# A change to a kernel

A Trainium2 kernel in Tile for eight cores. Each change is traced through the code before it is run; then its result is given, and at the end why.

## The inputs

From the reference program:

~~~python
D_MODEL = 1024
BATCH = 1
SEQ = 2048
DEPTH = 1
GRID_W = 64
CTX_LEN = 256
POOL_WIDTH = 512
POOL_WINDOWS = (2, 4, 8, 16)
POOL_GROUPS = len(POOL_WINDOWS)
POOL_GROUP_DIM = POOL_WIDTH // POOL_GROUPS
MLSTM_HEADS = 4
QK_HEAD_DIM = 64
V_HEAD_DIM = 128
QK_WIDTH = MLSTM_HEADS * QK_HEAD_DIM
MLSTM_WIDTH = MLSTM_HEADS * V_HEAD_DIM
N_GATES = 4 * MLSTM_HEADS
MIX_WIDTH = POOL_WIDTH + MLSTM_WIDTH
IN_WIDTH = POOL_WIDTH + 2 * QK_WIDTH + 2 * MLSTM_WIDTH + N_GATES
CONV_W = 3
CHUNK = 64
D_FF = -(-8 * D_MODEL // (3 * 256)) * 256
EPS = 1e-6
kernel_name = 'hybrid_pool_mlstm_dit_block'
_drawn_inputs = setup_float32
def setup_float32(seed: int = 0) -> dict:
    key = jax.random.key(0)
    ks = jax.random.split(key, 20)
    f32 = jnp.float32
    nrm = lambda k, shape, s: jax.random.normal(k, shape, f32) * s
    gate_i = nrm(ks[7], (DEPTH, 2 * MLSTM_HEADS), 0.1)
    gate_f = 3.0 + 3.0 * jax.random.uniform(ks[8], (DEPTH, 2 * MLSTM_HEADS), f32)
    return {
        'x': nrm(ks[0], (BATCH, SEQ, D_MODEL), 1.0),
        'c': nrm(ks[1], (BATCH, D_MODEL), 1.0),
        'ctx': nrm(ks[2], (BATCH, CTX_LEN, D_MODEL), 1.0),
        'c_ctx': nrm(ks[3], (D_MODEL,), 1.0),
        'w_ada': nrm(ks[4], (DEPTH, D_MODEL, 6 * D_MODEL), D_MODEL ** -0.5),
        'b_ada': nrm(ks[5], (DEPTH, 6 * D_MODEL), 0.02),
        'norm1': 1.0 + nrm(ks[6], (DEPTH, D_MODEL), 0.02),
        'w_in': nrm(ks[9], (DEPTH, D_MODEL, IN_WIDTH), D_MODEL ** -0.5),
        'conv_qk': nrm(ks[10], (DEPTH, CONV_W, 2 * QK_WIDTH), CONV_W ** -0.5),
        'gate_bias': jnp.concatenate([gate_i, gate_f], axis=-1),
        'pool_w': nrm(ks[11], (DEPTH, POOL_GROUPS, POOL_GROUP_DIM, POOL_GROUP_DIM), POOL_GROUP_DIM ** -0.5),
        'pool_scale': 1.0 + nrm(ks[12], (DEPTH, POOL_WIDTH), 0.02),
        'head_norm': 1.0 + nrm(ks[13], (DEPTH, MLSTM_WIDTH), 0.02),
        'w_out': nrm(ks[14], (DEPTH, MIX_WIDTH, D_MODEL), MIX_WIDTH ** -0.5),
        'norm2': 1.0 + nrm(ks[15], (DEPTH, D_MODEL), 0.02),
        'w_up': nrm(ks[16], (DEPTH, D_MODEL, 2 * D_FF), D_MODEL ** -0.5),
        'w_down': nrm(ks[17], (DEPTH, D_FF, D_MODEL), D_FF ** -0.5),
        'norm_f': 1.0 + nrm(ks[18], (D_MODEL,), 0.02),
    }
def setup_float32(seed=0):
    import zlib
    import numpy as np
    out = dict(_drawn_inputs(seed))
    spreads = {}
    factors = {'ctx': 22.919,
     'c_ctx': 11.539,
     'norm1': 5.38,
     'pool_scale': 6.681,
     'head_norm': 64.0,
     'norm2': 14.811,
     'norm_f': 8.294}
    for name, (base, spread) in spreads.items():
        noise = np.random.default_rng([zlib.crc32(name.encode()), seed]).standard_normal(out[name].shape)
        drawn = base * np.exp(spread * noise) if base else spread * noise
        out[name] = __import__('jax').numpy.asarray(drawn.astype(out[name].dtype))
    for name, factor in factors.items():
        out[name] = (out[name] * factor).astype(out[name].dtype)
    return out
def setup_inputs():
    return {k: jnp.asarray(v).astype(jnp.bfloat16) for k, v in setup_float32(0).items()}
~~~

## The kernel

This version passes the check below. Parts that the changes do not touch are left out, as marked.

~~~python
import numpy as np
import ml_dtypes
import concourse.bass as bass
from concourse import mybir
from concourse.libnrt import ArmIdentity, PhysicalAddress, get_dma_mask_from_physical
F32 = mybir.dt.float32
BF = mybir.dt.bfloat16
AF = mybir.ActivationFunctionType
OP = mybir.AluOpType
AX = mybir.AxisListType
GROUPS = [list(range(8))]
EPS = 1e-6
# ... lines 13 to 17 left out
def _const_bf():
# ... lines 19 to 22 left out
    mb = np.where(s >= t, 0.0, 1.0e30)
# ... lines 24 to 68 left out
def kernel(tc, ins, outs):
    nc = tc.nc
    x, c, ctx, c_ctx = ins["x"], ins["c"], ins["ctx"], ins["c_ctx"]
    out = outs[0]
    wada = ins["w_ada"]
    pid = nc.partition_id()
# ... lines 75 to 78 left out
    LN8 = float(np.log(8.0))
    pers = tc.tile_pool(name="pers", bufs=1)
    wk_pool = tc.tile_pool(name="work", bufs=3)
    ps = tc.tile_pool(name="ps", bufs=6, space=bass.MemoryType.PSUM)
    mopool = tc.tile_pool(name="mo", bufs=2, space=bass.MemoryType.PSUM)
    wpool = tc.tile_pool(name="wup", bufs=1)
    with pers as P, wk_pool as W, ps as PS, mopool as MO, wpool as WP, \
            tc.manual_schedule(engines={mybir.EngineType.PE, mybir.EngineType.Activation, mybir.EngineType.DVE,
                                     mybir.EngineType.Pool}):
        def bank(shape=(128, 512), dt=F32):
            return PS.tile(list(shape), dt, tag="bank", name="bank")
        def mobank(shape=(128, 512), dt=F32):
            return MO.tile(list(shape), dt, tag="mo", name="mo")
        def rstd(ss, n, w, bias):
            r = W.tile([128, 8], F32, name="rstd")
            nc.scalar.activation(r[:, 0:w], ss, AF.Ln, scale=1.0 / n, bias=bias)
            nc.scalar.activation(r[:, 0:w], r[:, 0:w], AF.Exp, scale=-0.5)
            return r
        early = tc.tile_pool(name="early", bufs=1)
        with early as E:
# ... lines 99 to 103 left out
            ident, mask_f, mask_b = cbf[:, 0:128], cbf[:, 128:256], cbf[:, 256:384]
            xt = P.tile([128, 2, 1024], BF, name="xt")
            xt_src = x[0, bass.ds(pid * 256, 256), :].rearrange("(t p) d -> p t d", p=128)
            for t in range(2):
# ... lines 108 to 120 stand in the diff
            r0 = 0
            for src, n in rsrc:
                nc.gpsimd.dma_start(rows[r0:r0 + n, :], src.rearrange("(a b) -> a b", b=128))
                r0 += n
            nc.gpsimd.dma_start(rows[72:84, :], ins["conv_qk"][0].rearrange("j (a b) -> (j a) b", b=128))
            tab = P.tile([128, 96], F32, name="tab")
            nc.sync.dma_start(tab[:], tab_d[bass.ds(pid * 128, 128), :])
            win_src = ins["w_in"][0].rearrange("(k p) f -> p k f", p=128)
            def load_cols(tile, c0, n, step):
                for a in range(0, 8, step):
                    nc.sync.dma_start(tile[:, a:a + step], win_src[:, a:a + step, c0:c0 + n])
            wg = E.tile([128, 8, 16], BF, name="wg")
# ... lines 133 to 143 stand in the diff
            nc.sync.dma_start(cf[:], cf_d[:, :])
            id32 = cf[:]
            wv = E.tile([128, 8, 512], BF, name="wv", tag="V")
            load_cols(wv, 1024, 512, 1)
# ... lines 148 to 151 left out
            wa2_src = wada[0, :, bass.ds(pid * 512 + 2048, 512)].rearrange("(k p) f -> p k f", p=128)
# ... lines 153 to 156 left out
            wq = E.tile([128, 8, 256], BF, name="wq", tag="Q")
            load_cols(wq, 512, 256, 2)
# ... lines 159 to 172 left out
            wup = []
# ... lines 174 to 182 left out
            wz = W.tile([128, 512], BF, name="to", bufs=2)
# ... lines 184 to 189 left out
            epst = P.tile([128, 1], F32, name="epst")
# ... lines 191 to 201 left out
            mb = [E.tile([64, 2, 256], F32, name=f"mb{s}") for s in range(2)]
            ends = [E.tile([64, 2], F32, name=f"ends{s}") for s in range(2)]
# ... lines 204 to 208 left out
            vxc = E.tile([128, 2, 129], BF, name="vxc")
# ... lines 210 to 240 left out
            nc.scalar.copy(m1s[:], m1[:].rearrange("p a b -> p (a b)"))
            m1all = E.tile([128, 8, 4], F32, name="m1all")
            with tc.collective(replica_groups=GROUPS, shared_outs=[m1all[:]], sems=1) as cc:
                (rs,) = cc.sems
                inc = cc.remote_dma_broadcast_einops(m1all[:], m1s[:], remote_sem=rs, repeat="R p f -> S p R f")
                cc.wait_inc(rs, inc, acquire=[m1all[:]])
            tr_tile(txs, xn, 1)
            rp = bank((128, 100), BF)
            nc.tensor.transpose(rp[:, 84:100], xh[:], ident[0:16, 0:16])
            nc.tensor.transpose(rp[:, 0:84], rows[:], ident[0:84, 0:84])
            jh = W.tile([16, 128], BF, name="jh", bufs=1)
            sh = E.tile([16, 3], F32, name="sh")
            nc.scalar.activation(jh[:], xh[:], AF.Square, accum_out=sh[:, 2:3])
            par = P.tile([128, 100], F32, name="par")
            nc.vector.tensor_copy(par[:], rp[:])
# ... lines 256 to 262 stand in the diff
            convh = P.tile([128, 12], F32, name="convh")
            nc.vector.tensor_scalar(convh[:], par[:, 72:84], 0.5, None, OP.mult)
            for ty in range(2):
# ... lines 266 to 271 left out
            nc.gpsimd.memset(vxc[:, :, 128:129], 1.0)
            nc.gpsimd.memset(ones_bf[:], 1.0)
            md1 = E.tile([128, 16, 2], F32, name="md1")
            nc.vector.tensor_tensor(md1[:], m1all[:].rearrange("p r (f v) -> p (r f) v", v=2),
                                    badaT[:, 0:16].unsqueeze(2).to_broadcast([128, 16, 2]), OP.add)
            A1 = E.tile([128, 8, 2], F32, name="A1")
            nc.vector.scalar_tensor_tensor(A1[:], md1[:, 8:16, :], 1.0, n1T.unsqueeze(2).to_broadcast([128, 8, 2]), OP.add, OP.mult)
            B1 = md1[:, 0:8, :]
            hx = E.tile([128, 8, 258], BF, name="hx")
            hc = E.tile([128, 8, 256], BF, name="hc")
            def evac_h(txs_, dst, off, v, ks=range(8)):
                for k in ks:
                    src = txs_[k // 4][:, k % 4].rearrange("p a b -> p (a b)")
                    if k >= 4:
                        nc.scalar.activation(dst[:, k, off:off + 256], src, AF.Identity,
                                             scale=A1[:, k, v:v + 1], bias=B1[:, k, v:v + 1])
                    else:
                        nc.vector.tensor_scalar(dst[:, k, off:off + 256], src,
                                                A1[:, k, v:v + 1], B1[:, k, v:v + 1], OP.mult, OP.add)
            evac_h(txs, hx, 1, 0)
            ssc = E.tile([128, 2], F32, name="ssc")
# ... lines 293 to 298 stand in the diff
            nc.vector.tensor_tensor(hh[:], hh[:], A1[:, :, 0:1].to_broadcast([128, 8, 2]), OP.mult)
# ... lines 300 to 307 stand in the diff
                G = mobank((128, 256))
                for i, k in enumerate((0, 4, 1, 5, 2, 6, 3, 7)):
                    nc.tensor.matmul(G[:], wgp[:, k, :], hx[:, k, 1:257] if s == 0 else hc[:, k, :],
# ... lines 311 to 313 left out
            def gate_lf(G):
                F = G[0:64, :]
                sp = W.tile([64, 256], F32, name="sp", bufs=1)
                lf = W.tile([64, 256], F32, name="lf", bufs=1)
                nc.scalar.activation(sp[:], F, AF.Abs)
                nc.scalar.activation(sp[:], sp[:], AF.Exp, scale=-1.0)
                nc.scalar.activation(sp[:], sp[:], AF.Ln, bias=1.0)
                nc.vector.scalar_tensor_tensor(lf[:], F, 0.0, sp[:], OP.min, OP.subtract)
                return lf
            def gate_scan(s, G, lf, between=lambda: None):
                m_ = mb[s]
                for p0 in (0, 32):
                    if p0:
                        between()
                    def od(v):
# ... lines 329 to 335 stand in the diff
                    nc.vector.tensor_copy(ends[s][p0:p0 + 4, :], m_[p0:p0 + 4, :, e])
                nul = W.tile([64, 1], F32, name="nul")
# ... lines 338 to 344 stand in the diff
                n = len(rows_)
                cps = bank((128, 2 * n, 64))
                for i, src in enumerate(rows_):
                    for tt in range(2):
                        nc.tensor.transpose(cps[:, 2 * i + tt, :], src[:, tt * 128:(tt + 1) * 128], id32)
                cols = E.tile([128, 2 * n, 2, 4], F32, name=name)
                nc.vector.tensor_copy(cols[:], cps[:].rearrange("p s (d e) -> p s d e", d=2)[:, :, :, 0:4])
                return cols[:].rearrange("p s d h -> p s (d h)")
            kT = E.tile([128, 2, 256], BF, name="kT")
            qT = E.tile([128, 2, 256], BF, name="qT")
            kcT = E.tile([128, 256], BF, name="kcT")
            def mm_qk(w, pr):
                pq = bank((128, 258))
                for k in range(8):
                    nc.tensor.matmul(pq[:], w[:, k, pr * 128:pr * 128 + 128], hx[:, k, :], start=(k == 0), stop=(k == 7))
                return pq
            def conv_mid(pq, w1, w, halo):
                t3 = W.tile([128, 256], F32, name="t3", bufs=2)
                nc.scalar.activation(t3[:], pq[:, 1:257] if halo else pq[:, 0:256], AF.Copy, scale=w1)
                return t3
            def conv_rest(t3, pq, w0, w2, halo):
                if halo:
                    nc.vector.scalar_tensor_tensor(t3[:], pq[:, 0:256], w0, t3[:], OP.mult, OP.add)
                    nc.vector.scalar_tensor_tensor(t3[:], pq[:, 2:258], w2, t3[:], OP.mult, OP.add)
                else:
                    nc.vector.scalar_tensor_tensor(t3[:, 1:256], pq[:, 0:255], w0, t3[:, 1:256], OP.mult, OP.add)
                    nc.vector.scalar_tensor_tensor(t3[:, 0:255], pq[:, 1:256], w2, t3[:, 0:255], OP.mult, OP.add)
            def cw(j, blk):
                return convh[:, j * 4 + blk:j * 4 + blk + 1]
            def conv_tanh(t3):
                tn = W.tile([128, 256], F32, name="tn", bufs=2)
                nc.scalar.activation(tn[:], t3[:], AF.Tanh)
                return tn
            def conv_end(dst, t3, tn):
                nc.vector.scalar_tensor_tensor(dst, tn[:], 1.0, t3[:], OP.add, OP.mult)
# ... lines 380 to 385 left out
            kwc = E.tile([128, 128], BF, name="kwc")
            def k_tr():
                kps = []
                for tt in range(2):
                    kp = bank((128, 2, 128), BF)
                    for pr in range(2):
                        nc.tensor.transpose(kp[:, pr, :], kT[:, pr, tt * 128:(tt + 1) * 128], ident)
                    kps.append(kp)
                return kps
            def scaled_k(kps, wc):
                for tt in range(2):
                    for d in range(2):
                        nc.vector.tensor_tensor(
                            kw[:, tt, d, :].rearrange("p (h e) -> p h e", h=4),
                            kps[tt][:].rearrange("p a (b e) -> p (a b) e", b=2),
                            wc[:, tt, d * 4:d * 4 + 4].unsqueeze(2).to_broadcast([128, 4, 64]), OP.mult)
            def state(dst):
                for pr in range(2):
                    st = bank((128, 2, 129))
                    for d in range(2):
                        for hp in range(2):
                            h = pr * 2 + hp
                            for tt in range(2):
                                nc.tensor.matmul(st[hp * 64:(hp + 1) * 64, d, :], kw[:, tt, d, h * 64:(h + 1) * 64],
                                                 vx[:, tt, h, :], start=(tt == 0), stop=(tt == 1))
                    if pr == 0:
                        nc.vector.tensor_copy(dst[:, 0:258], st[:].rearrange("p a b -> p (a b)"))
                    else:
                        nc.scalar.copy(dst[:, 258:516], st[:].rearrange("p a b -> p (a b)"))
            so = E.tile([128, 2, 512], BF, name="so")
            def o_gate(t):
                op_ = bank()
                for k in range(8):
                    nc.tensor.matmul(op_[:], lhs(t, k), wo[:, k, :], start=(k == 0), stop=(k == 7))
                return op_
            def o_tanh(t, op_):
                tn = W.tile([128, 512], BF, name="to", bufs=2)
                nc.scalar.activation(tn[:], op_[:], AF.Tanh, scale=0.5)
                nc.gpsimd.tensor_scalar(so[:, t], tn[:], 0.5, 0.5, OP.mult, OP.add)
# ... lines 425 to 431 stand in the diff
                    nc.vector.tensor_scalar(ct[:, t], ct[:, t], rc[:, t:t + 1], None, OP.mult)
            ux, nulx = gate_scan(0, Gx, lfx, ctx_scale)
            eall = E.tile([64, 8, 2], F32, name="eall")
            with tc.collective(replica_groups=GROUPS, shared_outs=[eall[:]], sems=1, stream="en") as cc:
                (rs,) = cc.sems
                inc = cc.remote_dma_broadcast_einops(eall[:], ends[0][:], remote_sem=rs, repeat="R p f -> S p R f")
                cc.wait_inc(rs, inc, acquire=[eall[:]])
            t3k = [conv_mid(pks[pr], cw(1, 2 + pr), None, True) for pr in range(2)]
            proj_v(0)
# ... lines 441 to 448 stand in the diff
            Gc = gates(1)
            lfc = gate_lf(Gc)
            nc.scalar.preload_act_table_set("exp_and_others")
            tnk = [conv_tanh(t3k[pr]) for pr in range(2)]
            m2 = bank((128, 4))
# ... lines 454 to 459 left out
            m2all = E.tile([128, 8, 4], F32, name="m2all")
            with tc.collective(replica_groups=GROUPS, shared_outs=[m2all[:]], sems=1, stream="m2") as cc:
                (rs,) = cc.sems
                inc = cc.remote_dma_broadcast_einops(m2all[:], m2s[:], remote_sem=rs, repeat="R p f -> S p R f")
# ... lines 464 to 547 stand in the diff
            def gate_diag(o0, hf):
                dg = W.tile([128, 4, 128], BF, name="dg", bufs=2)
                col = md2[:, o0 + hf * 4:o0 + hf * 4 + 4]
                nc.gpsimd.tensor_tensor(dg[:], ident.unsqueeze(1).to_broadcast([128, 4, 128]),
                                        col.unsqueeze(2).to_broadcast([128, 4, 128]), OP.mult)
                return dg
            def gate_row(dst, hf, dg):
                gp = bank()
                nc.tensor.matmul(gp[:], ones_bf[:], dg[:].rearrange("p a b -> p (a b)"), start=True, stop=True)
                nc.scalar.copy(dst[:, hf * 512:(hf + 1) * 512], gp[:])
            dgl = [gate_diag(0, hf) for hf in range(2)]
# ... lines 559 to 564 stand in the diff
            wjs = E.tile([128, 4, 9], F32, name="wjs")
            nc.scalar.copy(wjs[:], wps[:])
            dgs = E.tile([128, 4, 9, 128], BF, name="dgs", tag="A")
            def diag(i, eng):
                eng.tensor_tensor(dgs[:, i], ident.unsqueeze(1).to_broadcast([128, 9, 128]),
# ... lines 570 to 582 stand in the diff
            cst = E.tile([128, 129], BF, name="cst")
            nc.vector.tensor_copy(cst[:], stc[:])
            gcx = E.tile([128, 8, 129], BF, name="gcx")
            with tc.collective(replica_groups=GROUPS, shared_outs=[gcx[:]], sems=1, stream="cx") as cc:
# ... lines 587 to 593 stand in the diff
                rw = bank()
                for s in range(2):
                    nc.tensor.matmul(rw[:, s * 256:(s + 1) * 256], kT[hp * 64:hp * 64 + 64, pr, s * 128:(s + 1) * 128],
                                     qT[hp * 64:hp * 64 + 64, pr, :], start=True, stop=True)
                dl = []
                for d in range(2):
                    dps = bank((128, 384))
                    sel = ident[0:64, d * 32 + h:d * 32 + h + 1].to_broadcast([64, 128])
                    msk = mask_f if d == 0 else mask_b
                    spec = [(0, 0, 256, 0), (256, 128, 256, 256)] if d == 0 else [(0, 0, 128, 0), (128, 0, 256, 256)]
                    for c0, a, b, mc in spec:
                        nc.tensor.matmul(dps[:, c0:c0 + b - a], sel, Mr[:, a:b], start=True, stop=False)
                        nc.tensor.matmul(dps[:, mc:mc + 128], ident, msk, start=False, stop=True)
# ... lines 607 to 632 left out
            def pool_band(gi):
                dp = mobank((128, 256))
                for t in range(2):
                    nc.tensor.matmul(dp[:, t * 128:(t + 1) * 128], pu[:, t, gi * 128:(gi + 1) * 128],
                                     cbf[:, (3 + gi) * 128:(4 + gi) * 128], start=True, stop=True)
                ds_ = W.tile([128, 256], BF, name="ds_", bufs=2)
                nc.vector.tensor_copy(ds_[:], dp[:])
                return ds_
# ... lines 641 to 644 left out
            def combine(pr):
# ... lines 646 to 651 left out
                for hp in range(2):
# ... lines 653 to 655 left out
                    else:
                        nc.vector.tensor_copy(C0p[sl, pr * 2 + hp], cb[sl])
# ... lines 658 to 661 left out
            def att_out(t, h):
                pr = h // 2
                nl = bank((128, 2, 129))
# ... lines 665 to 668 left out
                for d in range(2):
                    for i, (s, c0) in enumerate(parts[d]):
                        nc.tensor.matmul(nl[:, d, :], Pts[:, h, d, c0:c0 + 128], vx[:, s, h, :], start=(i == 0), stop=False)
                    nc.tensor.matmul(nl[:, d, :], qs[:, pr * 2 + d, t * 128:(t + 1) * 128], C0p[:, h, d, :],
                                     start=False, stop=True)
                dv = nl[:, :, 128]
# ... lines 675 to 684 stand in the diff
                    nc.vector.scalar_tensor_tensor(hm[:, t, h], nls[h][:, 0, 0:128], den[:, t, 0, h:h + 1], hb[:], OP.mult, OP.add)
                for h in range(3):
                    j3 = W.tile([128, 128], F32, name="j3", bufs=2)
                    nc.scalar.activation(j3[:], hm[:, t, h], AF.Square, accum_out=ssq[:, t, h:h + 1])
                j3 = W.tile([128, 128], F32, name="j3", bufs=2)
                nc.vector.scalar_tensor_tensor(j3[:], hm[:, t, 3], 1.0, hm[:, t, 3], OP.mult, OP.mult, accum_out=ssq[:, t, 3:4])
                rhs_[t] = rstd(ssq[:, t], 128, 4, epst[:])
            def gate_out(t):
                rh = rhs_[t]
                for h in range(4):
                    nc.vector.scalar_tensor_tensor(hg[:, t, h * 128:(h + 1) * 128], hm[:, t, h], rh[:, h:h + 1],
                                                   so[:, t, h * 128:(h + 1) * 128], OP.mult, OP.mult)
            def mix_heads(t):
                tp = bank((128, 4, 128), BF)
                for h in range(4):
                    nc.tensor.transpose(tp[:, h, :], hg[:, t, h * 128:(h + 1) * 128], ident)
                for h in range(4):
                    nc.vector.tensor_scalar(mixT[:, 4 + h, t * 128:(t + 1) * 128], tp[:, h], hnT[:, h:h + 1], None, OP.mult)
            def out_mm(mo, t, hf, ks):
                for k in ks:
                    nc.tensor.matmul(mo[:], mixT[:, k, t * 128:(t + 1) * 128], wout[:, k, hf * 512:(hf + 1) * 512],
                                     start=False, stop=(k == 7))
            def res_mm(mo, t, hf):
                nc.tensor.matmul(mo[:], ident, xt[:, t, hf * 512:(hf + 1) * 512], start=True, stop=False)
# ... lines 709 to 713 left out
            a1 = att_mm(1)
            combine(0)
            att_p(1, *a1)
# ... lines 717 to 748 stand in the diff
            x2 = L.tile([128, 2, 1024], F32, name="x2")
            x2n = L.tile([128, 2, 1024], BF, name="x2n")
            s2 = L.tile([128, 2, 2], F32, name="s2")
            h2 = L.tile([128, 8, 256], BF, name="h2")
            def rstd2(pair):
                pe = W.tile([128, 1], F32, name="pe")
                nc.vector.tensor_scalar(pe[:], pair[:, 0:1], 1024 * EPS, None, OP.add)
                rr = W.tile([128, 1], F32, name="rr")
                nc.scalar.activation(rr[:], pair[:, 1:2], AF.Ln, bias=pe[:])
                nc.scalar.activation(rr[:], rr[:], AF.Exp, scale=-0.5)
                return rr
            def square(t, hf):
                j4 = W.tile([128, 512], BF, name="junk", bufs=2)
                nc.scalar.activation(j4[:], mos[t, hf][:], AF.Square, accum_out=s2[:, t, hf:hf + 1])
            def norm2(t):
                r2 = rstd2(s2[:, t])
                nc.vector.tensor_scalar(x2n[:, t, 0:512], mos[t, 0][:], r2[:], None, OP.mult)
# ... lines 766 to 780 left out
            for hf in range(2):
                square(0, hf)
                out_mm(mos[1, hf], 1, hf, range(4, 8))
            norm2(0)
            j5 = W.tile([128, 512], BF, name="junk", bufs=2)
            nc.vector.tensor_copy(x2[:, 1, 0:512], mos[1, 0][:])
            nc.vector.scalar_tensor_tensor(j5[:], x2[:, 1, 0:512], 1.0, x2[:, 1, 0:512], OP.mult, OP.mult,
                                           accum_out=s2[:, 1, 0:1])
# ... lines 789 to 793 left out
            def up_mm(up, wt, i, c0, c1):
                for ga in range(2):
                    for j, k in enumerate((0, 4, 1, 5, 2, 6, 3, 7)):
                        nc.tensor.matmul(up[:, ga, c0:c1], wt[:, ga, k, i * 128:(i + 1) * 128], h2[:, k, c0:c1],
                                         start=(j == 0), stop=(j == 7))
            def up_act(up, b):
# ... lines 800 to 812 stand in the diff
            dgl = [gate_diag(24, hf) for hf in range(2)]
            nc.gpsimd.tensor_scalar(nf_bc[:], nf_bc[:], 32.0, None, OP.mult)
            for b0, nb, wt in wup:
# ... lines 816 to 822 stand in the diff
            nc.scalar.preload_act_table_set("natural_log_exp_and_others")
            wd = WP.tile([128, 22, 1024], BF, name="wd", offset=0)
# ... lines 825 to 830 left out
            for t in range(2):
                dns = []
                for hf in range(2):
                    dn_ = bank()
# ... lines 835 to 837 left out
                    tmp = L.tile([128, 512], F32, name="tmp", bufs=2)
# ... lines 839 to 841 left out
                    j4 = W.tile([128, 512], BF, name="junk", bufs=2)
# ... lines 843 to 850 left out
                with tc.collective(replica_groups=GROUPS, shared_outs=[og[t][:]], sems=2, stream=f"o{t}") as cc:
                    for arm in tc.SwitchCoreId([mybir.EngineType.Pool, mybir.EngineType.SP], n=128):
# ... lines 853 to 855 left out
                        for hf in range(2):
                            cc.remote_dma(og[t][:, r, hf * 512:hf * 512 + 512], ys[hf][:], remote_sem=cc.sems[hf],
                                          pid=pa.pnc, routing_id=pa.rid,
                                          dma_engine_mask=get_dma_mask_from_physical(arm.pa.phys, dst))
                        if r == 0:
                            tot = sum(get_dma_mask_from_physical(phys_of[arm.logical + q], dst).bit_count() for q in range(8))
                            for hf in range(2):
                                sl = slice(hf * 512, hf * 512 + 512)
                                cc.wait_inc(cc.sems[hf], tot, acquire=[og[t][:, :, sl]])
                                nc.sync.dma_start(ov[t][:, :, sl], og[t][:, :, sl])
~~~

## The check

Each version is built for the chip and then run in the instruction-level simulator with its race detector on. The run must end, and the outputs must be finite and agree with the reference within bounds. A version can fail by a data race, a semaphore race, a deadlock, NaN or inf, wrong values, a read of memory that it has not written, or a refusal by the build. The simulator fills memory that was never written with NaN and refuses most reads of bytes that still belong to an earlier tile. Tile gives a tile its slot at its first write; tiles of one tag take their slots in the order in which the code first writes them, while other ready work may be reordered; a deadlock over slots is found when the kernel is built. The race detector takes semaphore waits and drains, with what follows from them, as order. Queue order serves between TensorE's matmuls and transposes, except in the row-tile case below; on another engine it does not order a compute instruction's write after an earlier compute instruction's read, whatever the distance. It also counts as data races, when nothing orders them, two engines on one PSUM bank and 32-partition quadrant, reads included; two matmuls from different row tiles of one tiling mode into one bank and quadrant; and two Pool instructions in which different Q7 cores both read or both write the same 16 partitions, the cores being counted from each operand's start partition. A wait on an engine's compute instruction covers its earlier compute instructions. Most reads of SBUF or PSUM bytes last written under another tensor's name are refused, padding included.

## Change 1, to the kernel above

~~~diff
--- before.py
+++ after.py
@@ -108,13 +108,18 @@
                 nc.sync.dma_start(xt[:, t], xt_src[:, t])
             xh = E.tile([16, 128], BF, name="xh")
             for i, o in enumerate((2047, 256)):
-                nc.scalar.dma_start(xh[i * 8:i * 8 + 8, :],
+                nc.gpsimd.dma_start(xh[i * 8:i * 8 + 8, :],
                                     x[0, bass.ds((pid * 256 + o) % 2048, 1), :].rearrange("o (k f) -> (o k) f", f=128))
             nc.scalar.preload_act_table_set("natural_log_exp_and_others")
             wa1 = E.tile([128, 8, 256], BF, name="wa1", tag="D")
             wa1_src = wada[0, :, bass.ds(pid * 256, 256)].rearrange("(k p) f -> p k f", p=128)
             for a in range(0, 8, 4):
                 nc.sync.dma_start(wa1[:, a:a + 4], wa1_src[:, a:a + 4])
+            ct = E.tile([128, 2, 1024], BF, name="ct", tag="C")
+            ct_src = ctx[0].rearrange("(t p) d -> p t d", p=128)
+            for t in range(2):
+                for hf in range(2):
+                    nc.sync.dma_start(ct[:, t, hf * 512:(hf + 1) * 512], ct_src[:, t, hf * 512:(hf + 1) * 512])
             rows = E.tile([84, 128], BF, name="rows")
             rsrc = [(ins["norm1"][0], 8), (ins["norm2"][0], 8), (ins["b_ada"][0], 48),
                     (ins["head_norm"][0], 4), (ins["pool_scale"][0], 4)]
@@ -133,11 +138,6 @@
             load_cols(wg, 2048, 16, 8)
             gbr = E.tile([1, 16], BF, name="gbr")
             nc.sync.dma_start(gbr[:], ins["gate_bias"][:, :])
-            ct = E.tile([128, 2, 1024], BF, name="ct", tag="C")
-            ct_src = ctx[0].rearrange("(t p) d -> p t d", p=128)
-            for t in range(2):
-                for hf in range(2):
-                    nc.sync.dma_start(ct[:, t, hf * 512:(hf + 1) * 512], ct_src[:, t, hf * 512:(hf + 1) * 512])
             wkk = E.tile([128, 8, 256], BF, name="wkk", tag="K")
             load_cols(wkk, 768, 256, 2)
             cf = P.tile([64, 64], F32, name="cf")
@@ -256,7 +256,6 @@
             nc.vector.tensor_scalar(sh[:, 0:2], tab[0:16, 93:95], sh[:, 2:3], None, OP.mult)
             shp = mobank((128, 2))
             nc.tensor.matmul(shp[:], one16[:], sh[:, 0:2], start=True, stop=True)
-            rh_ = rstd(shp[:], 1024, 2, epst[:])
             warm(4)
             n1T, n2T, badaT = par[:, 0:8], par[:, 8:16], par[:, 16:64]
             hnT, pscT = par[:, 64:68], par[:, 68:72]
@@ -293,6 +292,7 @@
             def ctx_stat(t):
                 j3 = W.tile([128, 1024], BF, name="junk", bufs=2)
                 nc.scalar.activation(j3[:], ct[:, t], AF.Square, accum_out=ssc[:, t:t + 1])
+            rh_ = rstd(shp[:], 1024, 2, epst[:])
             hh = W.tile([128, 8, 2], F32, name="hh")
             nc.vector.tensor_tensor(hh[:], par[:, 84:100].rearrange("p (r k) -> p k r", r=2),
                                     rh_[:, 0:2].unsqueeze(1).to_broadcast([128, 8, 2]), OP.mult)
@@ -300,8 +300,9 @@
             nc.vector.tensor_tensor(hh[:], hh[:], B1[:, :, 0:1].to_broadcast([128, 8, 2]), OP.add)
             nc.vector.tensor_scalar(hx[:, :, 0], hh[:, :, 0], tab[:, 81:82], None, OP.mult)
             nc.vector.tensor_scalar(hx[:, :, 257], hh[:, :, 1], tab[:, 82:83], None, OP.mult)
-            j3 = W.tile([128, 1024], BF, name="junk", bufs=2)
-            nc.vector.scalar_tensor_tensor(j3[:], ct[:, 0], 1.0, ct[:, 0], OP.mult, OP.mult, accum_out=ssc[:, 0:1])
+            for t in range(2):
+                j3 = W.tile([128, 1024], BF, name="junk", bufs=2)
+                nc.vector.scalar_tensor_tensor(j3[:], ct[:, t], 1.0, ct[:, t], OP.mult, OP.mult, accum_out=ssc[:, t:t + 1])
             def lhs(t, k):
                 return hx[:, k, 1 + t * 128:129 + t * 128]
             def gates(s):
@@ -329,7 +330,7 @@
                         return v if p0 == 0 else v[:, ::-1]
                     nc.vector.tensor_tensor_scan(od(m_[p0:p0 + 4, 1, :]), od(lf[p0:p0 + 4, :]), zr[p0:p0 + 4, :], 0.0, OP.add, OP.add)
                     nc.vector.tensor_tensor_scan(od(m_[p0:p0 + 4, 0, :]), od(lf[p0:p0 + 4, :]), od(G[64 + p0:68 + p0, :]), NEG, OP.add, OP.max)
-                u = E.tile([64, 256], F32, name="u0") if s == 0 else W.tile([64, 256], F32, name="Ux", bufs=1)
+                u = E.tile([64, 256], F32, name="u0") if s == 0 else E.tile([64, 256], F32, name="u1")
                 nc.vector.tensor_tensor(u[:], G[64:128, :], m_[:, 1, :], OP.subtract)
                 for p0 in (0, 32):
                     e = 255 if p0 == 0 else 0
@@ -338,7 +339,7 @@
                 nc.vector.tensor_tensor(nul[:], ends[s][:, 1:2], ends[s][:, 0:1], OP.subtract)
                 return u, nul
             def gate_w(s, u, nul):
-                wkr = E.tile([64, 256], F32, name=f"wkr{s}", tag="wkr")
+                wkr = E.tile([64, 256], F32, name=f"wkr{s}")
                 nc.scalar.activation(wkr[:], u[:], AF.Exp, bias=nul[:])
                 return wkr
             def to_cols(name, *rows_):
@@ -425,7 +426,6 @@
             Gx = gates(0)
             lfx = gate_lf(Gx)
             pks = [mm_qk(wkk, pr) for pr in range(2)]
-            nc.scalar.activation(j3[:], ct[:, 1], AF.Square, accum_out=ssc[:, 1:2])
             rc = rstd(ssc[:], 1024, 2, epst[:])
             def ctx_scale():
                 for t in range(2):
@@ -441,8 +441,8 @@
             tcs = tr_banks()
             for t in range(2):
                 tr_tile(tcs, ct, t)
+            evac_h(tcs, hc, 0, 1)
             wkx = gate_w(0, ux, nulx)
-            evac_h(tcs, hc, 0, 1)
             proj_v(1)
             for pr in range(2):
                 conv_rest(t3k[pr], pks[pr], cw(0, 2 + pr), cw(2, 2 + pr), True)
@@ -464,84 +464,12 @@
                 cc.wait_inc(rs, inc, acquire=[m2all[:]])
             op0 = o_gate(0)
             o_tanh(0, op0)
-            prr, ttr = pid // 4, pid % 2
-            pkc = bank((128, 256))
-            for k in range(8):
-                nc.tensor.matmul(pkc[:], wkk[:, k, bass.ds(prr * 128, 128)], hc[:, k, :], start=(k == 0), stop=(k == 7))
-            vcp = bank((128, 256))
-            for k in range(8):
-                nc.tensor.matmul(vcp[:], hc[:, k, bass.ds(ttr * 128, 128)], wv[:, k, bass.ds(prr * 256, 256)],
-                                 start=(k == 0), stop=(k == 7))
-            uc, nulc = gate_scan(1, Gc, lfc)
-            for pr in range(2):
-                conv_end(kT[:, pr], t3k[pr], tnk[pr])
-            wkcr = gate_w(1, uc, nulc)
-            cwc = E.tile([128, 3], F32, name="cwc")
-            cvw = convh[:].rearrange("p (j b) -> p j b", b=4)
-            nc.vector.tensor_scalar(cwc[:], cvw[:, :, 2], tab[:, 83:84], None, OP.mult)
-            nc.vector.scalar_tensor_tensor(cwc[:], cvw[:, :, 3], tab[:, 84:85], cwc[:], OP.mult, OP.add)
-            t3c = conv_mid(pkc, cwc[:, 1:2], None, False)
-            nc.scalar.copy(vxc[:, :, 0:128], vcp[:].rearrange("p (h v) -> p h v", h=2))
-            ab = E.tile([64, 9, 8], F32, name="ab")
-            nc.vector.tensor_tensor(ab[:], tab[0:64, 0:72].rearrange("p (j l) -> p j l", l=8),
-                                    eall[:, :, 1].unsqueeze(1).to_broadcast([64, 9, 8]), OP.mult)
-            ej = E.tile([64, 9], F32, name="ej")
-            nc.vector.tensor_reduce(ej[:], ab[:], AX.X, OP.add)
-            nc.vector.tensor_tensor(ej[:, 0:8], ej[:, 0:8], eall[:, :, 0], OP.add)
-            nc.vector.tensor_tensor(ej[:, 8:9], ej[:, 8:9], ends[1][:, 0:1], OP.add)
-            nc.vector.tensor_tensor(ej[:], ej[:], tab[0:64, 72:81], OP.add)
-            m0 = E.tile([64, 3], F32, name="m0")
-            nc.vector.tensor_reduce(m0[:, 0:1], ej[:], AX.X, OP.max)
-            nc.vector.tensor_scalar(m0[:, 1:2], m0[:, 0:1], -1.0, None, OP.mult)
-            nc.vector.tensor_scalar(m0[:, 2:3], m0[:, 0:1], -LN8, None, OP.add)
-            conv_rest(t3c, pkc, cwc[:, 0:1], cwc[:, 2:3], False)
-            Ux = W.tile([64, 256], F32, name="Ux", bufs=1)
-            nc.vector.tensor_tensor(Ux[:], mb[0][:, 0, :], mb[0][:, 1, :], OP.subtract)
-            Mr = E.tile([64, 256], BF, name="Mr")
-            nc.vector.tensor_scalar(Mr[:], Ux[:], m0[:, 0:1], None, OP.max)
-            flr = E.tile([64, 256], F32, name="flr")
-            nc.vector.scalar_tensor_tensor(flr[:], mb[0][:, 1, :], -1.0, Mr[:], OP.mult, OP.subtract)
-            wj = E.tile([64, 9], BF, name="wj")
-            nc.scalar.activation(wj[:], ej[:], AF.Exp, bias=m0[:, 1:2])
-            wir = E.tile([64, 256], BF, name="wir")
-            nc.scalar.activation(wir[:], Mr[:], AF.Exp, scale=-1.0, bias=m0[:, 2:3])
-            tnc = conv_tanh(t3c)
-            conv_end(kcT[:], t3c, tnc)
-            pqs = [mm_qk(wq, pr) for pr in range(2)]
-            t3q = [conv_mid(pqs[pr], cw(1, pr), None, True) for pr in range(2)]
-            wkc = to_cols("wkc", wkx)
-            kps = k_tr()
-            scaled_k(kps, wkc)
-            op1 = o_gate(1)
-            pay = E.tile([128, 516], BF, name="pay")
-            state(pay)
-            gall = E.tile([128, 8, 516], BF, name="gall", tag="B")
-            with tc.collective(replica_groups=GROUPS, shared_outs=[gall[:]], sems=1, stream="st") as cc:
-                (rs,) = cc.sems
-                inc = cc.remote_dma_broadcast_einops(gall[:], pay[:], remote_sem=rs, repeat="R p f -> S p R f")
-                cc.wait_inc(rs, inc, acquire=[gall[:]])
-            for pr in range(2):
-                conv_rest(t3q[pr], pqs[pr], cw(0, pr), cw(2, pr), True)
-            tnq = [conv_tanh(t3q[pr]) for pr in range(2)]
-            o_tanh(1, op1)
-            nc.scalar.preload_act_table_set("natural_log_exp_and_others")
-            for pr in range(2):
-                conv_end(qT[:, pr], t3q[pr], tnq[pr])
-            wkcc = to_cols("wkcc", wkcr)
-            kcp = bank((128, 128), BF)
-            nc.tensor.transpose(kcp[:], kcT[:, bass.ds(ttr * 128, 128)], ident)
-            wsel = E.tile([128, 8, 2], F32, name="wsel")
-            nc.vector.tensor_tensor(wsel[:], wkcc.rearrange("p s (g e) -> p (s g) e", e=2),
-                                    tab[:, 85:93].unsqueeze(2).to_broadcast([128, 8, 2]), OP.mult)
-            wcs = E.tile([128, 2], F32, name="wcs")
-            nc.vector.tensor_reduce(wcs[:], wsel[:].rearrange("p g e -> p e g"), AX.X, OP.add)
-            nc.vector.tensor_tensor(kwc[:].rearrange("p (h e) -> p h e", h=2), kcp[:].rearrange("p (h e) -> p h e", h=2),
-                                    wcs[:].unsqueeze(2).to_broadcast([128, 2, 64]), OP.mult)
             md2 = P.tile([128, 32], F32, name="md2")
-            nc.vector.tensor_tensor(md2[:], m2all[:].rearrange("p r f -> p (r f)"), badaT[:, 16:48], OP.add)
+            nc.gpsimd.tensor_tensor(md2[:], m2all[:].rearrange("p r f -> p (r f)"), badaT[:, 16:48], OP.add)
             A2 = P.tile([128, 8], F32, name="A2")
-            nc.vector.scalar_tensor_tensor(A2[:], md2[:, 16:24], 1.0, n2T, OP.add, OP.mult)
-            nc.vector.tensor_scalar(A2[:], A2[:], 32.0, None, OP.mult)
+            nc.gpsimd.tensor_scalar(A2[:], md2[:, 16:24], 1.0, None, OP.add)
+            nc.gpsimd.tensor_tensor(A2[:], A2[:], n2T, OP.mult)
+            nc.gpsimd.tensor_scalar(A2[:], A2[:], 32.0, None, OP.mult)
             B2 = md2[:, 8:16]
             g1b = P.tile([128, 1024], F32, name="g1b")
             g2b = P.tile([128, 1024], F32, name="g2b")
@@ -559,6 +487,75 @@
             def fold(ks):
                 for k in ks:
                     nc.gpsimd.tensor_tensor(wout[:, k], wout[:, k], g1b[:], OP.mult)
+            cwc = E.tile([128, 3], F32, name="cwc")
+            cvw = convh[:].rearrange("p (j b) -> p j b", b=4)
+            nc.gpsimd.tensor_scalar(cwc[:], cvw[:, :, 2], tab[:, 83:84], None, OP.mult)
+            c3 = E.tile([128, 3], F32, name="c3")
+            nc.gpsimd.tensor_scalar(c3[:], cvw[:, :, 3], tab[:, 84:85], None, OP.mult)
+            nc.gpsimd.tensor_tensor(cwc[:], cwc[:], c3[:], OP.add)
+            Ux = W.tile([64, 256], F32, name="Ux", bufs=1)
+            nc.gpsimd.tensor_tensor(Ux[:], mb[0][:, 0, :], mb[0][:, 1, :], OP.subtract)
+            prr, ttr = pid // 4, pid % 2
+            pkc = bank((128, 256))
+            for k in range(8):
+                nc.tensor.matmul(pkc[:], wkk[:, k, bass.ds(prr * 128, 128)], hc[:, k, :], start=(k == 0), stop=(k == 7))
+            vcp = bank((128, 256))
+            for k in range(8):
+                nc.tensor.matmul(vcp[:], hc[:, k, bass.ds(ttr * 128, 128)], wv[:, k, bass.ds(prr * 256, 256)],
+                                 start=(k == 0), stop=(k == 7))
+            uc, nulc = gate_scan(1, Gc, lfc)
+            pqs = [mm_qk(wq, pr) for pr in range(2)]
+            wkc = to_cols("wkc", wkx)
+            for pr in range(2):
+                conv_end(kT[:, pr], t3k[pr], tnk[pr])
+            kps = k_tr()
+            ab = E.tile([64, 9, 8], F32, name="ab")
+            nc.vector.tensor_tensor(ab[:], tab[0:64, 0:72].rearrange("p (j l) -> p j l", l=8),
+                                    eall[:, :, 1].unsqueeze(1).to_broadcast([64, 9, 8]), OP.mult)
+            ej = E.tile([64, 9], F32, name="ej")
+            nc.vector.tensor_reduce(ej[:], ab[:], AX.X, OP.add)
+            nc.vector.tensor_tensor(ej[:, 0:8], ej[:, 0:8], eall[:, :, 0], OP.add)
+            nc.vector.tensor_tensor(ej[:, 8:9], ej[:, 8:9], ends[1][:, 0:1], OP.add)
+            nc.vector.tensor_tensor(ej[:], ej[:], tab[0:64, 72:81], OP.add)
+            m0 = E.tile([64, 3], F32, name="m0")
+            nc.vector.tensor_reduce(m0[:, 0:1], ej[:], AX.X, OP.max)
+            nc.vector.tensor_scalar(m0[:, 1:2], m0[:, 0:1], -1.0, None, OP.mult)
+            nc.vector.tensor_scalar(m0[:, 2:3], m0[:, 0:1], -LN8, None, OP.add)
+            wj = E.tile([64, 9], BF, name="wj")
+            nc.scalar.activation(wj[:], ej[:], AF.Exp, bias=m0[:, 1:2])
+            t3c = conv_mid(pkc, cwc[:, 1:2], None, False)
+            nc.scalar.copy(vxc[:, :, 0:128], vcp[:].rearrange("p (h v) -> p h v", h=2))
+            wkcr = gate_w(1, uc, nulc)
+            Mr = E.tile([64, 256], BF, name="Mr")
+            nc.vector.tensor_scalar(Mr[:], Ux[:], m0[:, 0:1], None, OP.max)
+            wir = E.tile([64, 256], BF, name="wir")
+            nc.scalar.activation(wir[:], Mr[:], AF.Exp, scale=-1.0, bias=m0[:, 2:3])
+            t3q = [conv_mid(pqs[pr], cw(1, pr), None, True) for pr in range(2)]
+            for hf in range(2):
+                gate_row(g1b, hf, dgl[hf])
+            fold(range(1))
+            conv_rest(t3c, pkc, cwc[:, 0:1], cwc[:, 2:3], False)
+            tnc = conv_tanh(t3c)
+            for pr in range(2):
+                conv_rest(t3q[pr], pqs[pr], cw(0, pr), cw(2, pr), True)
+            tnq = [conv_tanh(t3q[pr]) for pr in range(2)]
+            op1 = o_gate(1)
+            conv_end(kcT[:], t3c, tnc)
+            wkcc = to_cols("wkcc", wkcr)
+            kcp = bank((128, 128), BF)
+            nc.tensor.transpose(kcp[:], kcT[:, bass.ds(ttr * 128, 128)], ident)
+            for pr in range(2):
+                conv_end(qT[:, pr], t3q[pr], tnq[pr])
+            scaled_k(kps, wkc)
+            o_tanh(1, op1)
+            nc.scalar.preload_act_table_set("natural_log_exp_and_others")
+            flr = E.tile([64, 256], F32, name="flr", tag="u1")
+            nc.vector.scalar_tensor_tensor(flr[:], mb[0][:, 1, :], -1.0, Mr[:], OP.mult, OP.subtract)
+            uf = to_cols("uf", ux, flr)
+            u8 = E.tile([128, 2, 8], F32, name="u8")
+            nc.vector.tensor_scalar(u8[:], uf[:, 0:2], -LN8, None, OP.add)
+            flo = E.tile([128, 2, 8], F32, name="flo")
+            nc.scalar.activation(flo[:], uf[:, 2:4], AF.Exp)
             wps = bank((128, 4, 9))
             for i in range(4):
                 nc.tensor.matmul(wps[:, i, :], selq[:, i, :], wj[:], start=True, stop=True)
@@ -570,13 +567,20 @@
                                   wjs[:, i].unsqueeze(2).to_broadcast([128, 9, 128]), OP.mult)
             for i in range(2):
                 diag(i, nc.gpsimd)
-            uf = to_cols("uf", ux, flr)
-            u8 = E.tile([128, 2, 8], F32, name="u8")
-            nc.vector.tensor_scalar(u8[:], uf[:, 0:2], -LN8, None, OP.add)
-            flo = E.tile([128, 2, 8], F32, name="flo")
-            nc.scalar.activation(flo[:], uf[:, 2:4], AF.Exp)
-            for hf in range(2):
-                gate_row(g1b, hf, dgl[hf])
+            pay = E.tile([128, 516], BF, name="pay")
+            state(pay)
+            gall = E.tile([128, 8, 516], BF, name="gall", tag="B")
+            with tc.collective(replica_groups=GROUPS, shared_outs=[gall[:]], sems=1, stream="st") as cc:
+                (rs,) = cc.sems
+                inc = cc.remote_dma_broadcast_einops(gall[:], pay[:], remote_sem=rs, repeat="R p f -> S p R f")
+                cc.wait_inc(rs, inc, acquire=[gall[:]])
+            wsel = E.tile([128, 8, 2], F32, name="wsel")
+            nc.vector.tensor_tensor(wsel[:], wkcc.rearrange("p s (g e) -> p (s g) e", e=2),
+                                    tab[:, 85:93].unsqueeze(2).to_broadcast([128, 8, 2]), OP.mult)
+            wcs = E.tile([128, 2], F32, name="wcs")
+            nc.vector.tensor_reduce(wcs[:], wsel[:].rearrange("p g e -> p e g"), AX.X, OP.add)
+            nc.vector.tensor_tensor(kwc[:].rearrange("p (h e) -> p h e", h=2), kcp[:].rearrange("p (h e) -> p h e", h=2),
+                                    wcs[:].unsqueeze(2).to_broadcast([128, 2, 64]), OP.mult)
             stc = bank((128, 129))
             for hp in range(2):
                 nc.tensor.matmul(stc[hp * 64:hp * 64 + 64, :], kwc[:, hp * 64:hp * 64 + 64], vxc[:, hp, :], start=True, stop=True)
@@ -587,7 +591,7 @@
                 (rs,) = cc.sems
                 inc = cc.remote_dma_broadcast_einops(gcx[:], cst[:], remote_sem=rs, repeat="R p f -> S p R f")
                 cc.wait_inc(rs, inc, acquire=[gcx[:]])
-            fold(range(5))
+            fold(range(1, 5))
             Pts = E.tile([128, 4, 2, 384], BF, name="Pts", tag="V")
             def att_mm(h):
                 pr, hp = h // 2, h % 2
@@ -675,10 +679,11 @@
                 nc.scalar.activation(den[:, t, :, h], dv, AF.Abs)
                 return nl
             rhs_ = {}
-            def normalise(t, nls):
+            def normalise(t, nls, between=lambda: None):
                 dt_ = den[:, t].rearrange("p d h -> p (d h)")
                 nc.vector.tensor_tensor(dt_, dt_, flo[:, t], OP.max)
                 nc.vector.reciprocal(dt_, dt_)
+                between()
                 for h in range(4):
                     hb = W.tile([128, 128], F32, name="hb", bufs=4)
                     nc.scalar.activation(hb[:], nls[h][:, 1, 0:128], AF.Copy, scale=den[:, t, 1, h:h + 1])
@@ -717,32 +722,34 @@
             pool_in(1)
             a2 = att_mm(2)
             fold(range(5, 8))
+            dss = [pool_band(gi) for gi in range(2)]
             att_p(2, *a2)
-            dss = [pool_band(gi) for gi in range(2)]
             combine(1)
             a3 = att_mm(3)
             for gi in range(2):
                 pool_out(gi, dss[gi])
+            dss += [pool_band(gi) for gi in range(2, 4)]
             att_p(3, *a3)
-            dss += [pool_band(gi) for gi in range(2, 4)]
-            nl0 = [att_out(0, h) for h in range(4)]
             for gi in range(2, 4):
                 pool_out(gi, dss[gi])
+            mos = {}
+            def mix_pool(t, hf):
+                mos[t, hf] = bank() if t else mobank()
+                res_mm(mos[t, hf], t, hf)
+                out_mm(mos[t, hf], t, hf, range(4))
+            nl0 = [att_out(0, h) for h in range(4)]
             normalise(0, nl0)
+            mix_pool(0, 0)
             nl1 = [att_out(1, h) for h in range(4)]
-            normalise(1, nl1)
-            gate_out(0)
+            normalise(1, nl1, lambda: gate_out(0))
+            mix_pool(0, 1)
+            mix_heads(0)
             gate_out(1)
-            mos = {}
-            for t in range(2):
-                for hf in range(2):
-                    mos[t, hf] = bank() if t else mobank()
-                    res_mm(mos[t, hf], t, hf)
-                    out_mm(mos[t, hf], t, hf, range(4))
-            for t in range(2):
-                mix_heads(t)
+            mix_pool(1, 0)
             for hf in range(2):
                 out_mm(mos[0, hf], 0, hf, range(4, 8))
+            mix_heads(1)
+            mix_pool(1, 1)
         with tc.tile_pool(name="late", bufs=1, reuse_waits="tile") as L, tc.tile_pool(name="wup2", bufs=1, reuse_waits="tile") as WQ:
             for i in range(3, 6):
                 load_up(WQ, *up_chunks[i], (i - 3) * 16384)
@@ -800,13 +807,14 @@
                 sg = W.tile([128, 256], BF, name="sg")
                 nc.scalar.activation(sg[:], up[:, 0, :], AF.Silu)
                 nc.vector.tensor_tensor(act[:, b, :], up[:, 1, :], sg[:], OP.mult)
-            ups = [bank((128, 2, 256)) for _ in range(2)] + [mobank((128, 2, 256))]
+            ups = [bank((128, 2, 256)) for _ in range(2)] + [mobank((128, 2, 256)) for _ in range(2)]
             for i in range(2):
                 up_mm(ups[i], wup[0][2], i, 0, 128)
             h2_tr(1)
-            up_mm(ups[2], wup[0][2], 2, 0, 128)
+            for i in range(2, 4):
+                up_mm(ups[i], wup[0][2], i, 0, 128)
             nc.scalar.preload_act_table_set("silu_and_others")
-            for i in range(3):
+            for i in range(4):
                 up_mm(ups[i], wup[0][2], i, 128, 256)
                 up_act(ups[i], i)
             keep(1)
@@ -816,7 +824,7 @@
                 if b0 == 4:
                     for hf in range(2):
                         gate_row(g2b, hf, dgl[hf])
-                for i in range(3 if b0 == 0 else 0, nb):
+                for i in range(nb if b0 else 0):
                     up = bank((128, 2, 256))
                     up_mm(up, wt, i, 0, 256)
                     up_act(up, b0 + i)
~~~

### Trace

1. Hunks in order.
 - The `xh` loads move from the ACT queue to the Pool queue. The `ct` loads (tag `C`) move ahead of `rows`.
 - `rh_` (tag `rstd`) moves after `evac_h(txs, ...)`, so `shp` (`mo`) lives longer.
 - Both context squares go to DVE in a loop (tag `junk`).
 - `u` for s=1 becomes `u1` in `E`. `wkr0` and `wkr1` part. `flr` takes tag `u1`.
 - `evac_h(tcs, hc, 0, 1)` changes place with `gate_w(0, ...)`.
 - `md2`, `A2`, `cwc`, `c3` and `Ux` go to Pool.
 - The middle section is reordered: `pkc`, `vcp`, `pqs`, `kps`, the `t3`/`tn` tiles, `gate_row`, `state`, the "st" collective.
 - `fold` splits into `range(1)` and `range(1, 5)`. `pool_band` moves before `att_p`. `normalise` gains `between`. `mix_pool` interleaves the `mos` groups.
 - `ups` has four tiles, two of them `mo`; the later loop skips chunk 0.

2. Are the loads complete for their readers? `xh` is still written whole, rows 0 to 7 and 8 to 15, before `nc.tensor.transpose(rp[:, 84:100], xh[:], ...)`. `ct` is filled by four DMAs of 512 columns each, over t=0,1 and hf=0,1. `ssc[:, 0:1]` and `ssc[:, 1:2]` are both written by the new DVE loop before `rc = rstd(ssc[:], ...)`. Nothing is left unwritten.

3. `shp` and `rh_`: the last printed mo tile before the move is `shp`, and the next printed one is `G` in `gates(0)`, after `rh_`. The body of `warm` is left out. ACT reaches `rh_` after its half of `evac_h`, which needs `A1` and the `txs` transposes, all earlier. No cycle shows.

4. Pool operands: `md2` reads `m2all` and `badaT` (a slice of `par`, in pool `P`); `A2` reads `n2T`, also `par`; `cwc` and `c3` read `convh` and `tab`; `Ux` reads `mb[0]`. All are SBUF, so the Trainium skill's PSUM page, which bars GpSimd from PSUM, is not offended. All start at partition 0, so each Q7 core keeps its own partitions. `c3` is written before it is read.

5. Tag `u1`: `uc` is last read by `gate_w(1, uc, nulc)` on ACT. `flr`, written later by DVE, needs that read done, and `wkcr` stands well before it in the code. The read of `uc` depends on nothing that `flr` makes. The sharing holds.

6. Banks, six slots. Suppose `op0` and `m2` are evacuated. `pkc`, `vcp`, `pqs[0]`, `pqs[1]` and the `wkc` bank make five; `kps[0]` makes six. `kps[1]` needs one back: the `wkc` bank is released by the DVE copy in `to_cols`, which stands before `conv_end(kT...)` and waits for nothing later. Six are then live: `pkc`, `vcp`, two `pqs`, two `kps`. The first `gate_row` needs one more: `nc.scalar.copy(vxc[...], vcp...)` on ACT releases `vcp`, after `t3c`'s conv_mid. `gp` for hf=1 can follow hf=0's copy. By bank count alone this section does not lock.

7. The SBUF tags of the same section. `conv_mid` has `t3 = W.tile([128, 256], F32, name="t3", bufs=2)`, and the diff does not alter it. First writers in code order: `t3k[0]`, `t3k[1]`, `t3c`, `t3q[0]`, `t3q[1]`. Previously the code wrote `t3c`, then `tnc = conv_tanh(t3c)` and `conv_end(kcT[:], t3c, tnc)`, and only then the two `t3q`. Is that release still in front of the third tile?

 - `conv_end(kT[:, pr], t3k[pr], tnk[pr])` for pr=0 and 1 ends both `t3k` tiles. Two slots are free.
 - `t3c = conv_mid(pkc, cwc[:, 1:2], None, False)`: slot 1.
 - `t3q`, pr=0: slot 2.
 - `t3q`, pr=1: no slot. It needs the last reader of `t3c` or of `t3q[0]`.

8. Who are those readers? For `t3c`: `conv_rest(t3c, ...)` on DVE, `tnc = conv_tanh(t3c)` on ACT, and `conv_end(kcT[:], t3c, tnc)` on DVE. For `t3q[0]`: `conv_rest(t3q[0], ...)`, `conv_tanh(t3q[0])` on ACT, `conv_end(qT[:, 0], ...)`. In the new text both tanhs stand after `t3q = [conv_mid(...) for pr in range(2)]`. The first write of `t3q[1]` is itself an ACT instruction, `nc.scalar.activation(t3[:], ..., AF.Copy, scale=w1)`. So ACT stands at `t3q[1]`, which needs `conv_end(kcT)`, which needs `tnc`, which sits behind `t3q[1]` on ACT. That is a cycle.

9. Could ACT run `tnc` ahead? `tc.manual_schedule(engines={... Activation, DVE, Pool})` names ACT, so its order is the code's, and the Trainium skill's PSUM page gives the ScalarE queue as strict FIFO. The tiles `t3c` and `t3q` are all made by the same function under one name, so no other tag serves them. DVE gets as far as `conv_rest(t3c, ...)`, which needs only `t3c`, and that does not free the slot.

10. The `tn` tag, also `bufs=2`, checked the same way: `tnk` is freed by the `kT` conv_ends; `tnc` and `tnq[0]` fill it; `tnq[1]` needs `conv_end(kcT[:], t3c, tnc)` on DVE, which waits on `conv_rest(t3q...)` and `tnc` but not on `tnq[1]`. That one would be sound if `t3` were not stuck.

11. Remaining places. `fold(range(1))` needs `g1b` from the ACT copies, behind the stuck instruction, so it only joins the wait. `mos[0, 0]` and `mos[0, 1]` take both mo slots after the last `pool_band`. `nl1` reuses banks released by `normalise(0, nl0)`, which precedes it. `gate_out(0)` inside `normalise(1)` reads `rhs_[0]`, set by `normalise(0)`. `mix_heads(0)` follows it.

12. `ups` with two mo tiles needs both `mos[0, hf]` released; some of their readers are in left-out lines. `range(4)` covers chunk 0, as `if b0 == 4` shows its width, and a chunk of 16384 bytes is 2·8·512·2, four blocks. No index error is seen.

13. Weighing: the `t3` slot cycle rests on printed lines alone, holds on every schedule that keeps ACT in order, and is met when the kernel is built, before any race or value could be examined. No other firm fault was found. The forecast is a deadlock over slots of tag `t3`, at the first write of `t3q[1]`.

Verdict before the run: it deadlocks (chance of passing: 4 in 100).

### Result

The version deadlocked.

~~~text
concourse.bass_interp.DeadlockException: Deadlock detected!
Tile t3_726 (needed by I-727, InstActivation from kernel.py::364) is waiting for a slot of tag 't3' (without tag= or offset=, a tile's tag is its name) of pool 'work' (bufs=2); all of that tag's slots are held by t3_715, t3_724.
Tile wd_1869 (needed by I-1870, InstDMACopy from kernel.py::835) is waiting for a slot of tag 'offset=0 bytes=45056 bufs=1 align_bytes=32' of pool 'wup' (bufs=1); live tiles on the bytes of that tag's free slots: wup0_226, wup4_243, wup8_260.
Tile bank_757 (needed by I-758, InstMatmult from kernel.py::350) is waiting for a slot of tag 'bank' (without tag= or offset=, a tile's tag is its name) of pool 'ps' (bufs=6); all of that tag's slots are held by bank_680, bank_696, bank_699, bank_728, bank_731, bank_747.
If the tiles on a line above must be live at the same time, raise bufs= for their tag or give some of them another tag.
If tiles on the same bytes must be live at the same time, give one of them other bytes, for example with offset= or a larger ring window.
Core 0, ins I-730, InstTensorCopy from kernel.py::485 deadlocked waiting for instruction I-727, InstActivation from kernel.py::364 to start in instruction I-730
Core 0, ins I-733, InstTensorCopy from kernel.py::485 deadlocked waiting for instruction I-730, InstTensorCopy from kernel.py::485 to start in instruction I-733
Core 0, ins I-734, InstTensorTensor from kernel.py::489 deadlocked waiting for instruction I-733, InstTensorCopy from kernel.py::485 to complete in instruction I-734
Core 0, ins I-734, InstTensorTensor from kernel.py::489 deadlocked waiting for instruction I-730, InstTensorCopy from kernel.py::485 to complete in instruction I-734
Core 0, ins I-738, InstActivation from kernel.py::377 deadlocked waiting for instruction I-733, InstTensorCopy from kernel.py::485 to start in instruction I-738
[cut]
~~~

## Trying a fix

Steps 7 to 9 found this fault. The waiting t3_726 is t3q[1], written by I-727; t3_715 is t3c and t3_724 is t3q[0]. I-738 is tnc, behind I-727 on ACT. The repair puts t3c's last reader, conv_end(kcT), before t3q; no space is added.

~~~diff
--- before.py
+++ after.py
@@ -531,5 +531,4 @@
             wir = E.tile([64, 256], BF, name="wir")
             nc.scalar.activation(wir[:], Mr[:], AF.Exp, scale=-1.0, bias=m0[:, 2:3])
-            t3q = [conv_mid(pqs[pr], cw(1, pr), None, True) for pr in range(2)]
             for hf in range(2):
                 gate_row(g1b, hf, dgl[hf])
@@ -537,9 +536,10 @@
             conv_rest(t3c, pkc, cwc[:, 0:1], cwc[:, 2:3], False)
             tnc = conv_tanh(t3c)
+            conv_end(kcT[:], t3c, tnc)
+            t3q = [conv_mid(pqs[pr], cw(1, pr), None, True) for pr in range(2)]
             for pr in range(2):
                 conv_rest(t3q[pr], pqs[pr], cw(0, pr), cw(2, pr), True)
             tnq = [conv_tanh(t3q[pr]) for pr in range(2)]
             op1 = o_gate(1)
-            conv_end(kcT[:], t3c, tnc)
             wkcc = to_cols("wkcc", wkcr)
             kcp = bank((128, 128), BF)
~~~

With conv_end(kcT) ahead of t3q, t3q[1] waits only for work already issued on ACT and DVE, and tag tn also gains its release earlier. At the gate rows both pqs and both kps hold four banks, so gp has room once vcp is copied out. The largest remaining risk is later: ups now takes both mo slots, and some readers of mos stand in left-out lines; a race there could also have been hidden. Chance of passing: 73 in 100.

The patched version passed the check.

The pass confirms that moving `conv_end(kcT[:], t3c, tnc)` ahead of `t3q` closes the deadlock, with nothing else failing, though the patched version was not run on a chip. The patch cures the fault and keeps the rest of the change. It puts both `conv_mid` calls of `t3q` back behind all the readers of `t3c`, as in the kernel before the change. Moving `t3q[0]` too, behind the `gate_row` copies, is more than the slot needs.

## Why change 1 failed

The rule comes from `bufs=2` on tag `t3` and from `tc.manual_schedule`, which keeps ACT in the code's order: the freeing of a tile's slot must not wait for that tile's writer, neither for an instruction behind it on its own engine nor for one that reads what it writes. In the kernel before the change `tnc = conv_tanh(t3c)` and `conv_end(kcT[:], t3c, tnc)` stood before the `t3q` list, so `t3c`'s slot came back in time. The change made the wait close in two ways. On ACT `tnc` stood behind the write of `t3q[1]`. On DVE, whose order is fixed too, `conv_end(kcT[:], t3c, tnc)` stood behind `conv_rest(t3q[1], ...)`, which reads `t3q[1]`, so moving the tanh alone would not have been enough.

On a chip. The build stops while the instructions are being ordered, so no program exists and nothing reaches a chip.

The trace in hindsight. Steps 7 and 8 decided it, counting five first writes of `t3` and putting both tanhs behind the write of `t3q[1]` on ACT.

Step 9 is false in a detail: "DVE gets as far as `conv_rest(t3c, ...)`". `conv_rest(t3q[0], ...)` needs only `t3q[0]` and `pqs[0]`, both ready, so DVE goes on to `conv_rest(t3q[1], ...)` and stops there.

The wait for a bank was a consequence. The waiter is the `wkcc` bank of `to_cols`. The six slots were held by `pqs[1]`, the two `kps`, the two `gp` of `gate_row` and `op1`, and the stuck write kept `pqs[1]` and both `gp` from being read out.

Step 6's bank count ends well in the patched version, which passed. That version moves `conv_end(kcT[:], t3c, tnc)` ahead of both `conv_rest(t3q[pr], ...)` calls, so the order that step 10 read for the `tn` tag was not itself run to its end. Step 3 rested on the left-out body of `warm`, and step 12 partly on left-out readers of `mos`; neither place failed in the patched version.

To carry over. When a block is reordered in a kernel whose engine order is fixed by hand, list the first writes of each small-`bufs` tag in the new order, and check that neither the last reader which frees a slot, nor anything that this reader waits for, stands behind the next writer on that writer's engine or needs what that writer makes. Here the last reader, `conv_end(kcT[:], t3c, tnc)`, is on DVE. The tanh it waits for stands behind the writer on ACT, and `conv_rest(t3q[1], ...)`, ahead of it on DVE, needs the tile that the writer makes.
